# A change to a kernel

A Trainium2 kernel in raw Bass. Each change is traced through the code before it is run; then its result is given, and at the end why.

## The inputs

From the reference program:

~~~python
D_MODEL = 1024
BATCH = 1
SEQ = 512
DEPTH = 1
DEC_BATCH = 8
DEC_SEQ = 8
PAST_LEN = 4096
PAGE_SIZE = 128
HG_HEADS = 8
HG_DK = D_MODEL // HG_HEADS
HG_DV = HG_DK
HG_WIDTH = HG_HEADS * HG_DK
HG_CHUNK = 32
NSA_HEADS = 16
NSA_HD = D_MODEL // NSA_HEADS
NSA_KV_HEADS = 4
NSA_GROUP = NSA_HEADS // NSA_KV_HEADS
NSA_WIDTH = NSA_HEADS * NSA_HD
KV_WIDTH = NSA_KV_HEADS * NSA_HD
N_NSA_BRANCH = 3
CMP_BLOCK = 32
SEL_BLOCK = 64
SEL_TOPK = 8
WINDOW = 512
Q_BLOCK = 128
SEL_Q_BLOCK = 64
FORCE_BONUS = 1.0e4
ATT_SCALE = NSA_HD ** -0.5
N_BRANCH = 2
D_FF = 2816
CONV_W = 3
EPS = 1e-6
NEG = -1e30
IN_SPLITS = (HG_WIDTH,) * 4 + (NSA_WIDTH,) + (KV_WIDTH,) * 6 + (NSA_HEADS * N_NSA_BRANCH, N_BRANCH * D_MODEL)
IN_COLS = sum(IN_SPLITS)
IN_OFFSETS = [int(o) for o in np.cumsum(IN_SPLITS)[:-1]]
kernel_name = 'hybrid_hgrn2_nsa_convffn_step'
_drawn_inputs = setup_inputs
def setup_inputs(seed: int = 0) -> dict:
    key = jax.random.key(seed)
    ks = jax.random.split(key, 24)
    f32 = jnp.float32
    n_pages = PAST_LEN // PAGE_SIZE
    n_used = DEC_BATCH * n_pages
    n_pool = (5 * n_used + 3) // 4
    wb = min(WINDOW, PAST_LEN)
    nrm = lambda k, shape, s: jax.random.normal(k, shape, f32) * s
    page_table = jax.random.permutation(ks[0], n_pool)[:n_used].reshape(DEC_BATCH, n_pages).astype(jnp.int32)
    return {
        'x_prompt': nrm(ks[1], (BATCH, SEQ, D_MODEL), 1.0),
        'x_sample': nrm(ks[2], (DEC_BATCH, DEC_SEQ, D_MODEL), 1.0),
        'cache_cmp_kv': nrm(ks[3], (DEPTH, n_pool, PAGE_SIZE, 2, NSA_KV_HEADS, NSA_HD), 1.0),
        'cache_sel_kv': nrm(ks[4], (DEPTH, n_pool, PAGE_SIZE, 2, NSA_KV_HEADS, NSA_HD), 1.0),
        'page_table': page_table,
        'state_win_kv': nrm(ks[5], (DEPTH, DEC_BATCH, wb, 2, NSA_KV_HEADS, NSA_HD), 1.0),
        'state_hgrn': nrm(ks[6], (DEPTH, DEC_BATCH, HG_HEADS, HG_DK, HG_DV), 0.5),
        'state_conv': nrm(ks[7], (DEPTH, DEC_BATCH, CONV_W - 1, 2 * D_FF), 1.0),
        'w_in': nrm(ks[8], (DEPTH, D_MODEL, IN_COLS), D_MODEL ** -0.5),
        'hg_lb_logits': nrm(ks[9], (DEPTH + 1, HG_WIDTH), 0.1),
        'hg_norm_g': 1.0 + nrm(ks[10], (DEPTH, HG_DV), 0.05),
        'w_out': nrm(ks[11], (DEPTH, D_MODEL, D_MODEL), D_MODEL ** -0.5),
        'w_up': nrm(ks[12], (DEPTH, D_MODEL, 2 * D_FF), D_MODEL ** -0.5),
        'conv_w': nrm(ks[13], (DEPTH, CONV_W, 2 * D_FF), 0.5),
        'conv_b': nrm(ks[14], (DEPTH, 2 * D_FF), 0.01),
        'w_down': nrm(ks[15], (DEPTH, D_FF, D_MODEL), D_FF ** -0.5),
        'g_pre_mix': 1.0 + nrm(ks[16], (DEPTH, D_MODEL), 0.05),
        'g_post_mix': 1.0 + nrm(ks[17], (DEPTH, D_MODEL), 0.05),
        'g_pre_ffn': 1.0 + nrm(ks[18], (DEPTH, D_MODEL), 0.05),
        'g_post_ffn': 1.0 + nrm(ks[19], (DEPTH, D_MODEL), 0.05),
    }
def setup_inputs(seed=0):
    import zlib
    import numpy as np
    out = dict(_drawn_inputs(seed))
    spreads = {}
    factors = {'conv_b': 6.082}
    for name, (base, spread) in spreads.items():
        noise = np.random.default_rng([zlib.crc32(name.encode()), seed]).standard_normal(out[name].shape)
        drawn = base * np.exp(spread * noise) if base else spread * noise
        out[name] = __import__('jax').numpy.asarray(drawn.astype(out[name].dtype))
    for name, factor in factors.items():
        out[name] = (out[name] * factor).astype(out[name].dtype)
    return out
~~~

## The kernel

This version passes the check below. Parts that the changes do not touch are left out, as marked.

~~~python
import numpy as np
import concourse.bass as bass
from concourse import mybir
from contextlib import ExitStack
F32 = mybir.dt.float32
BF16 = mybir.dt.bfloat16
U32 = mybir.dt.uint32
I32 = mybir.dt.int32
ALU = mybir.AluOpType
ACT = mybir.ActivationFunctionType
AX = mybir.AxisListType
P = 128
D = 1024
T = 512
SB = 8
ST = 8
S = SB * ST
N = T + S
NHF = N // 2
KD = D // P
PT = T // P
TT = PT + 1
# ... lines 23 to 32 left out
NPG = 32
# ... lines 34 to 57 left out
B_NG = B_NQ + 4
B_MG = B_NG + 1
# ... lines 60 to 63 left out
PGC = 4
NPC = NPG // PGC
NC = NPC + 2
LAG = NC + 6
K_POOL = (0, 1, 2)
KAHEAD, VAHEAD = 4, 3
NKR, NVR = 6, 5
def wait(eng, semaphore, value):
    if value > 0:
        eng.wait_ge(semaphore, value)
def build(nc, x_p, x_s, cache_c, cache_s, ptab, win_kv, st_hg, st_cv, w_in, lb_lg, hg_g, w_out, w_up,
# ... lines 75 to 77 left out
    with ctx:
# ... lines 79 to 90 left out
        scanm = sb("scanm", [P, N])
# ... lines 92 to 130 left out
        def view(n, start=None):
            a = at[0] if start is None else start
            at[0] = a + n
            assert at[0] <= M, (at[0], M)
            return mem[:, a:a + n]
        hT = view(KD * N).rearrange("p (k n) -> p k n", n=N)
        a_ohg = at[0]
        ohg = view(KD * N).rearrange("p (k n) -> p k n", n=N)
        wring = view(NSLOT * KD * WB)
        wslot = [wring[:, s * KD * WB:(s + 1) * KD * WB] for s in range(NSLOT)]
# ... lines 141 to 149 left out
        qb, gb, eb, rb, fb, xb = [[view(N) for _ in range(2)] for _ in range(6)]
        vt = [view(TT * P).rearrange("p (i c) -> p i c", c=P) for _ in range(2)]
        vm = [view(CPT * P).rearrange("p (c v) -> p c v", v=P) for _ in range(PT)]
# ... lines 153 to 157 left out
        dec = [view(NCH + SB) for _ in range(2)]
        st = view((NCH + 1) * P).rearrange("p (c v) -> p c v", v=P)
        s0s = [view(SB * P).rearrange("p (b v) -> p b v", v=P) for _ in range(2)]
        s1s = view(SB * P).rearrange("p (b v) -> p b v", v=P)
        at[0] = a_h
        xt = [view(D) for _ in range(TT)]
        xn = [view(D) for _ in range(2)]
# ... lines 165 to 168 left out
        onsa = view(KD * N).rearrange("p (k n) -> p k n", n=N)
        kT = view(4 * N).rearrange("p (b g n) -> p b g n", b=2, g=2)
# ... lines 171 to 174 left out
        a_d = at[0]
        nqT = view(KD * N).rearrange("p (k n) -> p k n", n=N)
        pr = [[view(T) for _ in range(2)] for _ in range(2)] + [[view(T), scanm[:, 0:T]]]
        pT = [[view(T).rearrange("p (j t) -> p j t", t=P) for _ in range(2)] for _ in range(2)]
# ... lines 179 to 181 left out
        at[0] = a_d
# ... lines 183 to 185 left out
        nr = NSLOT * KD * WB // (PGC * KV)
        ering = [wring[:, s * PGC * KV:(s + 1) * PGC * KV].rearrange("p (g c) -> p g c", c=KV)
                 for s in [(B_MG % NSLOT * (nr // NSLOT) + i) % nr for i in range(nr)]]
        ering += [view(PGC * KV).rearrange("p (g c) -> p g c", c=KV) for _ in range(NKR + NVR - len(ering))]
        kTs = [view(2 * PGC * P).rearrange("p (g n) -> p g n", g=2) for _ in range(2)]
        pTs = [view(PGC * P).rearrange("p (j q) -> p j q", q=P)]
        kring, vring = ering[0:NKR], ering[NKR:]
# ... lines 193 to 198 left out
        psm, psg, pscT = view(P), view(P), [view(P) for _ in range(2)]
        pair, imp, imr, pen32 = view(NSB), view(NSB + 1), view(NSB + 1), view(NSB + 1)
        penq = [view(NSB + 1) for _ in range(2)]
        assert at[0] <= a_d
        a_x1 = a_kvt - SB * 2 * KV
        at[0] = a_x1
        x1 = view(TT * D).rearrange("p (i c) -> p i c", c=D)
        gqm, gqf = view(D), view(D)
        a_f = at[0]
        xr = [view(D) for _ in range(2)]
        hn = [view(D) for _ in range(2)]
        assert at[0] <= a_r
        at[0] = a_r + KD * N
# ... lines 212 to 218 stand in the diff
        EXT = EXS + SB * (ST + 2)
        ext = [[view(EXT) for _ in range(2)] for _ in range(2)]
        CVW = EXT - 2
        cva = [[view(EXT) for _ in range(2)] for _ in range(2)]
        sge = [view(EXT) for _ in range(2)]
        cog = [view(2 * (2 + 2 * SB)) for _ in range(2)]
        NCO = 2 + 2 * SB
        cvx = view(2 * FF)
        cvi, cvo = cvx[0:2 * SB, :], cvx[32:32 + NCO, :]
        tw = [view(KD // 2 * NHF, a_ohg + q * KD // 2 * NHF).rearrange("p (k n) -> p k n", n=NHF) for q in range(4)]
# ... lines 229 to 235 left out
        s4m = weights4(junk2[:, 0:4 * P])
# ... lines 237 to 240 left out
        ps = ctx.enter_context(nc.psum_tensor("ps", [P, 8, 512], F32))
# ... lines 242 to 316 left out
        pg_k = [sem(f"pg_k{i}") for i in range(NKR)]
        pg_g = [sem(f"pg_g{i}") for i in range(NKR)]
        pg_v = [sem(f"pg_v{i}") for i in range(NVR)]
        ek_ok = sem("ek_ok")
# ... lines 321 to 343 left out
        ons_ok = sem("ons_ok")
        mge_ok = sem("mge_ok")
        mp = sem("mp")
        mg_a = sem("mg_a")
        mg_v = sem("mg_v")
        ms_ok = sem("ms_ok")
        mt_ok = sem("mt_ok")
        u_hT = sem("u_hT")
# ... lines 352 to 379 left out
        def wcols(b):
# ... lines 381 to 394 left out
            if b < B_MG:
                return [(s[:, 0:KD * NH * BR].rearrange("p (k c) -> p k c", c=NH * BR),
                         w_in3[:, :, O_NG:O_NG + NH * BR])]
            if b < B_WO:
                o = O_MG + WB * (b - B_MG)
# ... lines 400 to 416 left out
        def pu(u):
            return ps[:, 2 * (u % 2):2 * (u % 2) + 2, 0:NHF]
        def halves(v):
            return v.rearrange("p (a n) -> p a n", a=2)
        def block_used(b):
# ... lines 422 to 427 left out
            if b < B_MG:
                return proj, U_NG + 1
            if b < B_WO:
                return mp, 7 * (b - B_MG) + 7
# ... lines 432 to 440 left out
        def hquads():
            return hT[:, 0:4, 0:NHF], hT[:, 0:4, NHF:N], hT[:, 4:8, 0:NHF], hT[:, 4:8, NHF:N]
        NPR = T - NHF
        def ext_n1(e):
            return e[:, 2 + NHF:2 + T], e[:, EXS:EXT].rearrange("p (b t) -> p b t", t=ST + 2)[:, :, 2:2 + ST]
        def n1_parts(v):
            return v[:, 0:NPR], v[:, NPR:NHF].rearrange("p (b t) -> p b t", t=ST)
# ... lines 448 to 453 left out
        STEPS = [(i, gp, r, br) for i in range(PT) for gp in range(2) for r in range(R) for br in range(2)]
# ... lines 455 to 459 left out
        def lands(ring, pages, window):
            n = []
            for kq in range(SB * (NPC + 1)):
                n.append((n[kq - ring] if kq >= ring else 0) + 16 * (pages if kq % (NPC + 1) < NPC else window))
            return n
        kland, gland = lands(NKR, PGC - len(K_POOL), 1), lands(NKR, len(K_POOL), 0)
        vland = lands(NVR, PGC, 1)
        def v_used(kq):
            bb, cc = divmod(kq - NVR, NPC + 1)
            return NC * bb + cc + 1
# ... lines 470 to 472 left out
        def _(sp):
            def weights(b):
                if b >= NSLOT:
                    sp.wait_ge(*block_used(b - NSLOT))
                for dst, src in wcols(b):
                    sp.dma_start(dst, src).then_inc(w_in_s[b % NSLOT], 16)
# ... lines 479 to 482 left out
            for k, a in enumerate((g_pm, g_pf)):
# ... lines 484 to 488 left out
            weights(0)
            weights(1)
# ... lines 491 to 493 left out
            for b in range(2, B_MG):
                weights(b)
# ... lines 496 to 501 left out
            def e_load(kq, what, pages):
                b, c = divmod(kq, NPC + 1)
                ring, sems = ((kring, pg_k), (vring, pg_v))[what]
                slot, signal = ring[kq % len(ring)], sems[kq % len(ring)]
                if c == NPC:
# ... lines 507 to 522 left out
            for s in range(NC * SB + LAG):
                b, c = divmod(s + KAHEAD, NC)
                if b < SB and c <= NPC:
                    kq = b * (NPC + 1) + c
                    if kq >= KAHEAD:
                        wait(sp, ek_ok, kq - NKR + 1)
                        e_load(kq, 0, K_SP)
                b, c = divmod(s + VAHEAD - LAG, NC)
                if 0 <= b < SB and c <= NPC:
                    kq = b * (NPC + 1) + c
# ... lines 533 to 541 stand in the diff
            sp.wait_ge(ons_ok, 1)
            sp.dma_start(gqm, g_qm.to_broadcast([P, D])).then_inc(par_in, 16)
            sp.dma_start(gqf, g_qf.to_broadcast([P, D])).then_inc(par_in, 16)
            sp.dma_start(cvi, st_cv.rearrange("l b w c -> (l b w) c")).then_inc(cvi_in, 16)
            for b in range(B_MG + NKR // 2 + 1, B_UP):
                weights(b)
            for i in range(TT):
                wait(sp, x1_ok, i - 1)
                sp.dma_start(xr[i % 2][0:TR[i], :], xrows(i)).then_inc(xr_in[i % 2], 16)
            for b in range(B_UP, B_ALL):
                weights(b)
# ... lines 553 to 564 left out
        def _(pool):
# ... lines 566 to 584 left out
            c(g.memset(scanm[:, T:N].rearrange("p (c t) -> p c t", t=ST)[:, :, 0:1], 0.0))
# ... lines 586 to 598 left out
            def gather(n):
                for _ in range(n):
# ... lines 601 to 641 left out
            def e_gather(kq):
                b, c = divmod(kq, NPC + 1)
                for j in K_POOL:
                    i = b * NPG + c * PGC + j
                    pool.indirect_dma_start(kring[kq % NKR][:, j, :], None, pool_rows,
                                            bass.IndirectOffsetOnAxis(sidx[:, i:i + 1], 0)).then_inc(pg_g[kq % NKR], 16)
# ... lines 648 to 650 left out
            for m, (i, gp, r, br) in enumerate(STEPS):
# ... lines 652 to 658 left out
            for s in range(NC * SB + LAG):
                b, c = divmod(s + KAHEAD, NC)
                if b < SB and c < NPC:
                    kq = b * (NPC + 1) + c
                    if kq >= KAHEAD:
                        wait(pool, ek_ok, kq - NKR + 1)
                        e_gather(kq)
            pool.wait_ge(es_ok, NC * SB)
            for q in range(KD):
                b = B_MG + q
# ... lines 669 to 672 left out
                g.tensor_tensor(s1m[q % 2], a21, a22, ALU.add).then_inc(ms_ok, 1)
# ... lines 674 to 679 left out
            def sums_w(j):
# ... lines 681 to 685 left out
                g.tensor_tensor(s1w[j % 2], a21, a22, ALU.add).then_inc(sw_s, 1)
# ... lines 687 to 713 left out
        def _(act):
            a = nc.scalar
            n_a = [0]
            def link(ins):
                ins.then_inc(a_dn, 1)
                n_a[0] += 1
                act.wait_ge(a_dn, n_a[0])
# ... lines 721 to 736 left out
            def h_sig(h, k, buf):
# ... lines 738 to 741 left out
                a.activation(halves(buf[h % 2]), pu(u), ACT.Sigmoid).then_inc(eq_ok, 1)
            def h_ef(h):
# ... lines 744 to 746 left out
                a.activation(halves(eb[h % 2]), pu(u), ACT.Sigmoid, scale=-1.0).then_inc(ef_ok, 1)
# ... lines 748 to 751 left out
            def h_v(h):
# ... lines 753 to 756 left out
                a.activation(vt[h % 2][0:S, PT, :], ps[0:S, b0 + 1, 0:P], ACT.Copy).then_inc(vt_ok, 1)
# ... lines 758 to 763 left out
            def h_ktok(h):
# ... lines 765 to 767 left out
                a.activation(ktok_s[0:S, :], ps[0:S, 6, 0:P], ACT.Copy).then_inc(ktok_ok, 1)
            def h_osq(h):
                act.wait_ge(o_ok, h + 1)
                a.activation(fb[h % 2][:, 0:T], ps[:, 7, :], ACT.Square)
                a.activation(fb[h % 2][:, T:N], ps[:, 6, 192:192 + S], ACT.Square).then_inc(osq_ok, 1)
            def h_rs(h):
# ... lines 774 to 776 left out
                link(a.activation(halves(q), ps[:, 4:6, 0:NHF], ACT.Ln, scale=1.0 / P, bias=epsc[:, :]))
                a.activation(q, q, ACT.Exp, scale=-0.5).then_inc(ors_ok, 1)
            def kv_rows(u):
                p, k = divmod(u - U_KV, 5)
                unit(u)
                if k < 4:
                    c0, i = (2 * p + k // 2) * KV, 2 * (k % 2)
                    ins = a.activation(kvt[:, i:i + 2, c0:c0 + KV], ps[:, 2 * (u % 2):2 * (u % 2) + 2, 0:KV], ACT.Copy)
                else:
                    for e in range(2):
                        c0 = (2 * p + e) * KV
                        ins = a.activation(kvt[0:S, PT, c0:c0 + KV], ps[64 * e:64 * e + S, 2 * (u % 2), 0:KV], ACT.Copy)
# ... lines 789 to 817 left out
            for k, (op, os) in enumerate(((cmp_p, cmp_s), (sel_p, sel_s), (win_p, None))):
# ... lines 819 to 827 left out
            for u in range(U_KT, U_CM):
                br, gp = divmod(u - U_KT, 2)
                unit(u)
                a.activation(kT[:, br, gp, 0:T], ps[:, 2 * (u % 2), :], ACT.Copy)
                a.activation(kT[:, br, gp, T:N], ps[:, 2 * (u % 2) + 1, 0:S], ACT.Copy).then_inc(kT_ok, 1)
            for u in range(U_NQ, U_NG):
                unit(u)
                a.activation(halves(nqT[:, u - U_NQ, :]), pu(u), ACT.Copy, scale=SCALE).then_inc(nq_ok, 1)
            unit(U_NG)
            for i in range(TT):
                ins = a.activation(gate[0:TR[i], i, :], ps[0:TR[i], 2 * (U_NG % 2), i * NH * BR:(i + 1) * NH * BR], ACT.Sigmoid)
# ... lines 839 to 842 left out
            def c_evac(i):
# ... lines 844 to 846 left out
                a.activation(pcT[i % 2], ps[:, 7, :].rearrange("p (g t) -> p g t", t=P), ACT.Copy).then_inc(cpT_ok, 1)
            c_exp(0)
            for n in range(NU + TLAG):
# ... lines 850 to 858 left out
                if m >= 0:
# ... lines 860 to 864 left out
                    a.activation(pT[m % 2][0][:, 0:i + 1, :], ps[:, 4, 0:(i + 1) * P].rearrange("p (j t) -> p j t", t=P),
                                 ACT.Copy).then_inc(pT_ok[0], 1)
                if n % NQ == NQ - 3 and n < NU - 3:
                    c_exp(n // NQ + 1)
            def e_c2(b):
                act.wait_ge(c1_ok, b + 1)
                a.activation(kcs, cbank[:, 0:2 * P].rearrange("p (g n) -> p g n", g=2), ACT.Copy, scale=1.0 / CB).then_inc(c2_ok, 1)
# ... lines 872 to 874 left out
            def e_c7(b):
                act.wait_ge(c7_ok, b + 1)
                if b >= 2:
                    act.wait_ge(epv_ok, NC * (b - 2) + 1)
                a.activation(pscT[b % 2], cbank[:, 384:512], ACT.Copy).then_inc(c10_ok, 1)
            def e_exp(b, ks):
                for k in ks:
                    if k == 0:
                        act.wait_ge(enm_ok, b + 1)
                    for q, (o, n) in enumerate(PIECES[k]):
# ... lines 885 to 895 left out
            for s in range(NC * SB + LAG):
                b, c = divmod(s, NC)
                if b < SB and c <= NPC:
                    kq = b * (NPC + 1) + c
                    act.wait_ge(ek_ok, kq + 1)
                    if kq >= 2:
                        bb, cc = divmod(kq - 2, NPC + 1)
                        act.wait_ge(es_ok, NC * bb + cc + 1)
                    a.activation(kTs[kq % 2], ps[:, 0:2, :], ACT.Copy).then_inc(ekT_ok, 1)
                m = s - LAG
                if m >= 0:
                    bb, cc = divmod(m, NC)
# ... lines 908 to 910 left out
                    if cc < NC - 1:
                        ins = a.activation(pTs[m % 2], src, ACT.Copy)
                    else:
                        ins = a.activation(pTs[m % 2][0:S, 0:2, :], src[0:S, 0:2, :], ACT.Copy)
                    ins.then_inc(epT_ok, 1)
                if b + 1 < SB:
                    if c == 3:
                        e_c2(b + 1)
                    if c == 5:
                        e_c5(b + 1)
                    if c == 7:
                        e_c7(b + 1)
# ... lines 923 to 938 stand in the diff
                w = WSEQ.index(("wo", i)) % 4
                act.wait_ge(wo_ok, i + 1)
                if i < PT:
                    link(a.activation(junk2[0:n].rearrange("p (a c) -> p a c", a=2), ps[0:n, 2 * w:2 * w + 2, :], ACT.Square,
                                      accum_out=st_ss[0:n, 1, i:i + 1]))
                else:
                    a.activation(wtail[0:S, 0:512], ps[0:S, 2 * w, :], ACT.Copy)
                    link(a.activation(wtail[0:S, 512:D], ps[64:64 + S, 2 * w, :], ACT.Copy))
                    link(a.activation(junk2[0:n], wtail[0:n], ACT.Square, accum_out=st_ss[0:n, 1, i:i + 1]))
                factor(n, st_ss[0:n, 1, i:i + 1], st_rs[0:n, 1, i:i + 1])
                act.wait_ge(x1_ok, i + 1)
                link(a.activation(junk2[0:n], x1[0:n, i, :], ACT.Square, accum_out=st_ss[0:n, 2, i:i + 1]))
                factor(n, st_ss[0:n, 2, i:i + 1], st_rs[0:n, 2, i:i + 1])
            act.wait_ge(hT_ok, 2 * TT)
            for x in range(2):
                for y in range(2):
                    a.activation(ext[x][y][:, 0:2], ones[:, 0:2], ACT.Copy, scale=0.0)
            def f_out(j):
                act.wait_ge(cot_ok, j + 1)
                a.activation(cvo.rearrange("p (a c) -> p a c", a=2)[:, :, j * P:(j + 1) * P],
                             ps[0:NCO, 6 + j % 2, 0:2 * P].rearrange("p (a c) -> p a c", a=2), ACT.Copy).then_inc(cvo_ok, 1)
# ... lines 960 to 963 left out
            def sigmoid(j):
                act.wait_ge(cnv_ok, j + 1)
                a.activation(sge[j % 2][:, 0:CVW], cva[j % 2][0][:, 0:CVW], ACT.Sigmoid).then_inc(sg_ok, 1)
            act.wait_ge(cin_ok, 1)
            for j in range(NF):
# ... lines 969 to 971 left out
                for x in range(2):
                    es = ext[j % 2][x][:, EXS:EXT].rearrange("p (b t) -> p b t", t=ST + 2)
                    a.activation(es[:, :, 0:2], hist(j, x).rearrange("p (b w) -> p b w", w=2), ACT.Copy)
                act.wait_ge(pp, 7 * j + 1)
                a.activation(e0[:, 2:2 + NHF], ps[:, 0, 0:NHF], ACT.Copy).then_inc(up_a, 1)
# ... lines 977 to 980 left out
                a.activation(e0[:, 2:2 + NHF], ps[:, 0, 0:NHF], ACT.Copy).then_inc(up_a, 1)
# ... lines 982 to 991 left out
            for h in range(2):
                for i in range(TT):
# ... lines 994 to 997 left out
                    if i == PT:
                        rows = fo[0:n, i, :] if h == 0 else ftail[0:n]
                        a.activation(rows[:, 0:256], ps[0:n, bank, 0:256], ACT.Copy)
                        link(a.activation(rows[:, 256:512], ps[64:64 + n, bank, 0:256], ACT.Copy))
                        k = 0 if h == 0 else 3
                        a.activation(junk3[0:n, 0:512], rows, ACT.Square, accum_out=st_ss[0:n, k, i:i + 1]).then_inc(fo_ok, 1)
                    elif h == 0:
                        a.activation(junk3[0:n, 0:512], ps[0:n, bank, :], ACT.Square, accum_out=st_ss[0:n, 0, i:i + 1])
                        a.activation(fo[0:n, i, :], ps[0:n, bank, :], ACT.Copy).then_inc(fo_ok, 1)
# ... lines 1007 to 1012 left out
        def _(dve):
# ... lines 1014 to 1018 left out
            def link(ins):
                mark(ins)
                dve.wait_ge(v_dn, n_v[0])
# ... lines 1022 to 1032 left out
            def tile_out(i, pairn, gcol, count):
# ... lines 1034 to 1036 left out
                v.tensor_tensor(hT[:, :, i * P:i * P + n], src, par[:, gcol:gcol + 8].unsqueeze(2).to_broadcast([P, KD, n]),
# ... lines 1038 to 1047 left out
            link(v.tensor_scalar(ptf[:, :], ptf[:, :], 32.0, q8f[:, 0:1], ALU.mult, ALU.add))
            link(v.tensor_copy(q4f[:, :], q4i[:, :]))
            link(v.tensor_copy(ptc, ptb))
            v.tensor_scalar(sidx[:, :], ptc, 2.0 * P, q4f[:, 0:1], ALU.mult, ALU.add)
            for q in range(8):
                ins = v.tensor_scalar(pidx[:, :, q], ptf[:, :], float(q), None, ALU.add)
            ins.then_inc(idx_ok, 1)
            dve.wait_ge(actc, 1)
            link(v.tensor_tensor(lbt[:, 0, :], lbt[:, 1, :], lbt[:, 2, :], ALU.add))
            link(v.reciprocal(lbt[:, 0, :], lbt[:, 0, :]))
            link(v.tensor_tensor(lb[:, :], lbt[:, 1, :], lbt[:, 0, :], ALU.mult))
            link(v.tensor_scalar(oml[:, :], lb[:, :], -1.0, 1.0, ALU.mult, ALU.add))
# ... lines 1060 to 1066 left out
            v.tensor_scalar(cpen[:, :, :], cm01[:, :, :], -NEG, NEG, ALU.mult, ALU.add)
            v.tensor_reduce(rmat[:, :], ident[:, :].rearrange("p (g r t) -> p g t r", g=G, r=R), AX.X, ALU.add)
# ... lines 1069 to 1083 left out
            def rowsum(n):
                for _ in range(n):
# ... lines 1086 to 1095 left out
                    else:
                        link(ins)
                        link(v.tensor_tensor(acc[:, 0:4 * KV], acc[:, 0:4 * KV], acc[:, 4 * KV:8 * KV], ALU.add))
                        v.tensor_tensor(cmt[:, b, :], acc[:, 0:2 * KV], acc[:, 2 * KV:4 * KV], ALU.add).then_inc(cg_used, 1)
# ... lines 1100 to 1153 left out
            def head_out(h):
# ... lines 1155 to 1159 left out
                v.tensor_tensor(ohg[:, h, :], q, gb[h % 2], ALU.mult).then_inc(ohg_ok, 1)
# ... lines 1161 to 1224 left out
            def heads_out(m):
                i, gp, r, _ = STEPS[m]
# ... lines 1227 to 1229 left out
                v.tensor_copy(onsa[p0:p0 + 64, h // 2, i * P:(i + 1) * P], ps[0:64, 6, 0:P])
                v.tensor_copy(onsa[p0:p0 + 64, h // 2 + 2, i * P:(i + 1) * P], ps[64:128, 6, 0:P]).then_inc(on_ok, 1)
# ... lines 1232 to 1264 left out
            def e_c6(b):
# ... lines 1266 to 1271 left out
                v.tensor_tensor(pair, pv2[:, :, 0], pv2[:, :, 1], ALU.add).then_inc(c6_ok, 1)
            def e_c8(b):
# ... lines 1274 to 1279 left out
                link(v.tensor_scalar(imp[0:q, 0:1], cbank[0:q, 0:1], BONUS, None, ALU.add))
# ... lines 1281 to 1288 left out
            def e_scale(b, pieces):
                for k in pieces:
                    for q, (a, n) in enumerate(PIECES[k]):
# ... lines 1292 to 1294 left out
            def e_out(b):
                dve.wait_ge(epv_ok, NC * (b + 1))
# ... lines 1297 to 1308 left out
            for s in range(NC * SB + LAG + 1):
                b, c = divmod(s, NC)
                w = sc[b % 2]
                m = s - LAG - 1
                if m >= 0 and m % NC == NC - 1:
                    e_out(m // NC)
                if s == NC * SB + 7:
                    dve.wait_ge(et_ok, NC * (SB - 1))
                    link(v.tensor_tensor(mtw[0], b12, b11, ALU.subtract))
                if s == NC * SB + 8:
                    v.tensor_tensor(mtw[1], b22, mtw[0], ALU.subtract).then_inc(mt_ok, 1)
                if s == NC * SB + 9:
                    v.tensor_tensor(mtw[2], b22, b12, ALU.subtract)
                    dve.wait_ge(mt_ok, 1)
                if s == NC * SB + 10:
                    v.tensor_tensor(mtw[3], b21, mtw[1], ALU.subtract).then_inc(mt_ok, 1)
                if b < SB:
                    x = est[:, b % 2, :]
                    dve.wait_ge(es_ok, s + 1)
                    if b >= 2:
                        dve.wait_ge(et_ok, s - 2 * NC + 1)
                    dve.wait_ge(v_dn, n_v[0])
                    bank = ps[:, 2 + s % 2, :]
                    if c < NPC:
                        link(v.tensor_tensor(w[:, c * 512:(c + 1) * 512].rearrange("p (s k) -> p s k", k=SELB),
                                             bank.rearrange("p (s k) -> p s k", k=SELB),
                                             penq[b % 2][:, 8 * c:8 * c + 8].unsqueeze(2).to_broadcast([P, 8, SELB]), ALU.add))
                        v.tensor_reduce(x[:, c:c + 1], w[:, c * 512:(c + 1) * 512], AX.X, ALU.max).then_inc(esc_ok, 1)
                    elif c == NPC:
                        v.tensor_tensor(w[:, SELW:SELW + ST], bank[:, 0:ST], pen8[:, 1, :], ALU.add)
                        link(v.tensor_copy(w[:, SELW + ST:SELW + WIN], bank[:, ST:WIN]))
                        v.tensor_reduce(x[:, 10:11], w[:, SELW:SELW + WIN], AX.X, ALU.max).then_inc(esc_ok, 1)
                    else:
                        mark(v.tensor_tensor(w[:, NPG * P:SELW], bank[:, 0:S], pnew[:, b, :], ALU.add))
                        link(v.tensor_tensor(w[:, SELW + WIN:SCW], bank[:, S:2 * S], pnew[:, b, :], ALU.add))
# ... lines 1344 to 1348 left out
                if c == 4 and 0 < b <= SB:
                    y = est[:, (b - 1) % 2, :]
                    dve.wait_ge(eex_ok, b)
                    link(v.tensor_reduce(y[:, 20:21], y[:, 14:19], AX.X, ALU.add))
# ... lines 1353 to 1359 left out
                    if c == 4:
                        e_c4(b + 1)
                    if c == 5:
                        e_c6(b + 1)
                    if c == 7:
                        e_c8(b + 1)
                    if c == 9:
                        e_c10(b + 1)
            def swapped():
# ... lines 1369 to 1404 stand in the diff
                    n = TR[i]
                    w = WSEQ.index(("wo", i)) % 4
                    dve.wait_ge(rs_ok, TT + 2 * i + 1)
                    dve.wait_ge(xr_in[i % 2], 16 * (i // 2 + 1))
                    wait(dve, xtr_ok, TT + i - 1)
                    hv = hn[i % 2][0:n]
                    wo = ps[0:n, 2 * w:2 * w + 2, :] if i < PT else wtail[0:n].rearrange("p (a c) -> p a c", a=2)
                    link(v.scalar_tensor_tensor(hv.rearrange("p (a c) -> p a c", a=2), wo,
                                                st_rs[0:n, 1, i:i + 1], gqm[0:n].rearrange("p (a c) -> p a c", a=2), ALU.mult, ALU.mult))
                    v.tensor_tensor(x1[0:n, i, :], hv, xr[i % 2][0:n], ALU.add).then_inc(x1_ok, 1)
# ... lines 1415 to 1425 left out
            def gated(j):
# ... lines 1427 to 1432 left out
                v.tensor_tensor(gT[:, j, T:N].rearrange("p (b t) -> p b t", t=ST), s3, b3, ALU.mult).then_inc(g_ok, 1)
            for j in range(NF):
                e0, e1 = ext[j % 2]
                p6, p5, p4 = [ps[:, q, 0:NHF] for q in (1, 2, 3)]
                u2, c22 = ext_n1(e0), ext_n1(e1)
                p1, u3 = e0[:, 2:2 + NHF], e1[:, 2:2 + NHF]
# ... lines 1439 to 1441 left out
                for o, x, y in zip(u2, n1_parts(p1), n1_parts(p6)):
                    ins = v.tensor_tensor(o, x, y, ALU.add)
# ... lines 1444 to 1447 left out
                v.tensor_tensor(u3, p1, p6, ALU.add).then_inc(up_v, 1)
                dve.wait_ge(up_v, 5 * j + 2)
                for o, x, y in zip(c22, n1_parts(u3), n1_parts(p5)):
                    ins = v.tensor_tensor(o, x, y, ALU.add)
# ... lines 1452 to 1454 left out
                v.tensor_tensor(u3, u3, p4, ALU.add).then_inc(up_v, 1)
                dve.wait_ge(pp, 7 * j + 7)
                for o, y in zip(u2, n1_parts(p5)):
                    ins = v.tensor_tensor(o, o, y, ALU.add)
                ins.then_inc(up_v, 1)
                for x in (1, 0):
                    dve.wait_ge(tap_ok, 2 * j + 2 - x)
                    for q in (1, 2):
                        e, o = ext[j % 2][x][:, q:q + CVW], cva[j % 2][x][:, 0:CVW]
                        k = x * NF + j
                        ins = v.scalar_tensor_tensor(o, e, cpar[:, q, k:k + 1], o, ALU.mult, ALU.add)
# ... lines 1466 to 1471 left out
            def half_sums(i):
                n = TR[i]
                dve.wait_ge(fo_ok, TT + i + 1)
                v.tensor_tensor(st_ss[0:n, 3, i:i + 1], st_ss[0:n, 3, i:i + 1], st_ss[0:n, 0, i:i + 1], ALU.add).then_inc(ssum_ok, 1)
            half_sums(0)
            for i in range(TT):
# ... lines 1478 to 1481 left out
                for h in range(2):
                    src = fo[0:n, i, :] if h == 0 else ps[0:n, (TT + i) % 8, :] if i < PT else ftail[0:n]
                    link(v.scalar_tensor_tensor(ftmp[0:n, :], src, st_rs[0:n, 3, i:i + 1], gqf[0:n, h * 512:(h + 1) * 512], ALU.mult, ALU.mult))
                    ins = v.tensor_tensor(x1[0:n, i, h * 512:(h + 1) * 512], x1[0:n, i, h * 512:(h + 1) * 512], ftmp[0:n, :], ALU.add)
# ... lines 1486 to 1491 left out
        def _(pe):
            t = nc.tensor
            def weights(b):
                pe.wait_ge(w_in_s[b % NSLOT], landed[b])
            def banks_free(u):
# ... lines 1497 to 1517 left out
                else:
                    pe.wait_ge(mge_ok, o - U_MG + 1)
            def feature(u, lhs):
                banks_free(u)
                for a in range(2):
                    for k in range(KD):
                        mm = t.matmul(ps[:, 2 * (u % 2) + a, 0:NHF], lhs(k), hT[:, k, a * NHF:(a + 1) * NHF],
                                      start=(k == 0), stop=(k == KD - 1))
                mm.then_inc(proj, 1)
            def rows(u, k3, b):
                banks_free(u)
                w = wslot[b % NSLOT].rearrange("p (k c) -> p k c", c=WB)
                for a, i in enumerate(range(2 * k3, min(2 * k3 + 2, TT))):
                    n = TR[i]
                    for k in range(KD):
                        mm = t.matmul(ps[0:n, 2 * (u % 2) + a, 0:WB], hT[:, k, i * P:i * P + n], w[:, k, :],
                                      start=(k == 0), stop=(k == KD - 1))
# ... lines 1535 to 1538 left out
            def head_unit(h, k):
                u = b = 4 * h + k
                weights(b)
# ... lines 1542 to 1573 left out
            def h_keys(h):
# ... lines 1575 to 1579 left out
                t.transpose(ps[0:S, 6, 0:P], e[:, T:N], ident[:, :]).then_inc(ktr_ok, 1)
                for i in range(PT):
                    t.matmul(ps[:, 5, i * P:(i + 1) * P], e[:, i * P:(i + 1) * P], x[:, i * P:(i + 1) * P], start=True, stop=True)
                t.matmul(ps[0:S, 6, 128:128 + S], e[:, T:N], x[:, T:N], start=True, stop=True).then_inc(at_ok, 1)
# ... lines 1584 to 1774 left out
            def e_values(m):
                bb, cc = divmod(m, NC)
# ... lines 1777 to 1784 left out
                if cc <= NPC:
                    vq = bb * (NPC + 1) + cc
                    pe.wait_ge(pg_v[vq % NVR], vland[vq])
                if cc <= NPC:
# ... lines 1789 to 1792 left out
                rows_in = P if cc <= NPC else S
                for j, gp, values in parts:
                    mm = t.matmul(obank[gp * S:(gp + 1) * S, 0:P], pTs[m % 2][0:rows_in, j, gp * S:(gp + 1) * S], values,
                                  start=False, stop=(cc == NC - 1 and j == 1), skip_group_check=True)
# ... lines 1797 to 1804 left out
            for s in range(NC * SB + LAG):
                b, c = divmod(s, NC)
                m = s - LAG
                bb, cc = divmod(m, NC)
                keys = b < SB and c <= NPC
                kq = b * (NPC + 1) + c
                if keys:
                    pe.wait_ge(pg_k[kq % NKR], kland[kq])
                    pe.wait_ge(pg_g[kq % NKR], gland[kq])
                    wait(pe, ekT_ok, kq)
                    for gp in range(2):
                        for j in range(PGC):
                            mm = t.transpose(ps[:, gp, j * P:(j + 1) * P], kring[kq % NKR][:, j, gp * P:(gp + 1) * P], ident[:, :])
                    mm.then_inc(ek_ok, 1)
                if m >= 0:
                    pe.wait_ge(epn_ok, NP * bb + min(cc // 2, NP - 1) + 1)
                    wait(pe, epT_ok, m - 1)
                    if cc < NC - 1:
                        o = cc * 512 if cc < NPC else SELW
                        for j in range(PGC):
                            mm = t.transpose(ps[:, 4 + m % 2, j * P:(j + 1) * P], sc[bb % 2][:, o + j * P:o + (j + 1) * P], ident[:, :])
                    else:
                        for j, o in enumerate((NPG * P, SELW + WIN)):
# ... lines 1828 to 1831 left out
                if b < SB:
                    wait(pe, esc_ok, s - 1)
                    for gp in range(2):
# ... lines 1835 to 1839 left out
                        else:
                            for br in range(2):
                                mm = t.matmul(out[:, br * S:(br + 1) * S], qbd[:, b, gp, :], kT[:, br, gp, T:N], start=True, stop=True)
# ... lines 1843 to 1852 left out
            e_values(NC * SB - 1)
# ... lines 1854 to 1860 left out
            def product(bank, lhs, rhs, first, count):
                for k in range(KD // 2):
                    mm = t.matmul(ps[:, bank, 0:NHF], lhs[:, k, :], rhs[:, k, :], start=(first and k == 0),
                                  stop=(k == KD // 2 - 1), skip_group_check=True)
                mm.then_inc(count, 1)
            b11, b12, b21, b22 = hquads()
            pe.wait_ge(ekT_ok, SB * (NPC + 1))
            pe.wait_ge(esc_ok, NC * SB)
            for q in range(KD):
                weights(B_MG + q)
                a11, a12, s3m, a22 = wquads(B_MG + q)
                wait(pe, mg_a, 2 * q)
# ... lines 1873 to 1875 left out
                wait(pe, mg_v, 5 * (q - 1) + 2)
                product(1, s2m[q % 2], mtw[1], True, mp)
                wait(pe, mg_v, 5 * (q - 1) + 5)
                product(2, s1m[q % 2], mtw[0], True, mp)
                pe.wait_ge(mg_a, 2 * q + 1)
                product(0, a12, b21, False, mp)
                pe.wait_ge(ms_ok, 4 * q + 3)
                pe.wait_ge(mt_ok, 2)
                pe.wait_ge(mg_v, 5 * q + 1)
                product(1, s3m, mtw[2], False, mp)
                wait(pe, mg_v, 5 * (q - 1) + 4)
                product(3, a22, mtw[3], True, mp)
                pe.wait_ge(ms_ok, 4 * q + 4)
                pe.wait_ge(mg_v, 5 * q + 3)
# ... lines 1890 to 1896 stand in the diff
                for j in range(NF):
                    for x in range(2):
                        mm = t.transpose(hist(j, x), cvi[:, x * FF + j * P:x * FF + (j + 1) * P], ident[0:2 * SB, 0:2 * SB])
                mm.then_inc(cin_ok, 1)
            for idx, (what, i) in enumerate(WSEQ):
                w = idx % 4
                if idx >= 4:
                    ww, j = WSEQ[idx - 4]
                    pe.wait_ge(x1_ok if ww == "wo" else hT_ok, j + 1 if ww == "wo" else TT + j + 1)
                n = TR[i]
                if what == "tr":
                    pe.wait_ge(xn_ok, TT + i + 1)
                    transposes(i, w, hn[i % 2])
                    continue
# ... lines 1911 to 1922 stand in the diff
            def cot(j):
                pe.wait_ge(cog_ok, j + 1)
                wait(pe, cvo_ok, j - 1)
                for x in range(2):
                    mm = t.transpose(ps[0:NCO, 6 + j % 2, x * P:(x + 1) * P], cog[j % 2][:, x * NCO:(x + 1) * NCO], ident[:, :])
                mm.then_inc(cot_ok, 1)
            pe.wait_ge(hT_ok, 2 * TT)
            pe.wait_ge(cvi_in, 16)
            for j in range(NF):
                weights(B_UP + j)
# ... lines 1933 to 1957 left out
            for h in range(2):
                if h == 1:
                    pe.wait_ge(cvo_ok, NF)
                for q, (k0, nk) in enumerate(DN_T):
                    b = B_DN + h * len(DN_T) + q
                    weights(b)
                    ws = wslot[b % NSLOT].rearrange("p (k c) -> p k c", c=512)
                    steps = [(k, i) for k in range(k0, k0 + nk) for i in range(TT)]
                    if h == 1 and q == len(DN_T) - 1:
                        steps.sort(key=lambda x: x[1])
                    for k, i in steps:
# ... lines 1969 to 1976 left out
                        else:
                            for e in range(2):
                                mm = t.matmul(ps[64 * e:64 * e + S, bank, 0:256], gT[:, k, T:N], ws[:, k - k0, 256 * e:256 * e + 256],
# ... lines 1980 to 1989 left out
def kernel(**inputs):
# ... lines 1991 to 1998 left out
    for i, shape in enumerate(_OUTS):
# ... lines 2000 to 2003 left out
~~~

## The check

Each version is built for the chip and then run in the instruction-level simulator with its race detector on. The run must end, and the outputs must be finite and agree with the reference within bounds. A version can fail by a data race, a semaphore race, a deadlock, NaN or inf, wrong values, a read of memory that it has not written, or a refusal by the build. The simulator fills memory that was never written with NaN and refuses most reads of bytes that still belong to an earlier tile.

## Change 1, to the kernel above

~~~diff
--- before.py
+++ after.py
@@ -212,7 +212,9 @@
         mgb = [view(N) for _ in range(2)]
         junk2 = view(D)
         wtail = view(D)
-        mtw = [view(KD // 2 * NHF, a_d + q * KD // 2 * NHF).rearrange("p (k n) -> p k n", n=NHF) for q in range(4)]
+        mgb += [view(N) for _ in range(2)]
+        p1b = junk2[:, 4 * P:4 * P + NHF]
+        mtw = [view(KD // 2 * NHF, a_d + P + q * KD // 2 * NHF).rearrange("p (k n) -> p k n", n=NHF) for q in range(4)]
         at[0] = a_f
         gT = view(NF * N).rearrange("p (j n) -> p j n", n=N)
         EXS = 2 + T
@@ -533,9 +535,10 @@
                     if kq >= NVR:
                         sp.wait_ge(epv_ok, v_used(kq))
                     e_load(kq, 1, list(range(PGC)))
-            sp.wait_ge(ek_ok, SB * (NPC + 1))
-            for b in range(B_MG, B_MG + NKR // 2):
-                weights(b)
+                if s == NC * SB:
+                    sp.wait_ge(ek_ok, SB * (NPC + 1))
+                    for b in range(B_MG, B_MG + NKR // 2):
+                        weights(b)
             sp.wait_ge(epv_ok, NC * SB)
             weights(B_MG + NKR // 2)
             sp.wait_ge(eo_ok, SB)
@@ -923,16 +926,17 @@
                 if c < 4 and 0 < b <= SB:
                     e_exp(b - 1, [c] if c < 3 else [3, 4])
             for q in range(KD):
+                m0, m1 = mgb[2 * (q % 2):2 * (q % 2) + 2]
                 act.wait_ge(mp, 7 * q + 1)
-                wait(act, u_hT, 2 * q)
-                a.activation(mgb[0][:, 0:NHF], ps[:, 0, 0:NHF], ACT.Copy).then_inc(mg_a, 1)
+                wait(act, mg_v, 5 * (q - 1) + 2)
+                a.activation(p1b, ps[:, 0, 0:NHF], ACT.Copy).then_inc(mg_a, 1)
                 act.wait_ge(mp, 7 * q + 4)
-                act.wait_ge(mg_v, 5 * q + 2)
-                a.activation(mgb[0][:, 0:NHF], ps[:, 0, 0:NHF], ACT.Sigmoid).then_inc(mg_a, 1)
+                wait(act, u_hT, 2 * (q - 1))
+                a.activation(m0[:, 0:NHF], ps[:, 0, 0:NHF], ACT.Sigmoid).then_inc(mg_a, 1)
                 act.wait_ge(mg_v, 5 * q + 4)
-                a.activation(mgb[1], mgb[1], ACT.Sigmoid).then_inc(mge_ok, 1)
+                a.activation(m1, m1, ACT.Sigmoid).then_inc(mge_ok, 1)
                 act.wait_ge(mg_v, 5 * q + 5)
-                a.activation(mgb[0][:, NHF:N], mgb[0][:, NHF:N], ACT.Sigmoid).then_inc(mge_ok, 1)
+                a.activation(m0[:, NHF:N], m0[:, NHF:N], ACT.Sigmoid).then_inc(mge_ok, 1)
             a.preload_act_table_set("natural_log_exp_and_others")
             for i in range(TT):
                 n = TR[i]
@@ -1369,36 +1373,43 @@
                 dve.wait_ge(sw_ok, 1)
                 v.tensor_copy(onsa[:, :, T:N].rearrange("p k (b t) -> p b k t", t=ST),
                               cbank.rearrange("p (b k t) -> p b k t", k=KD, t=ST)).then_inc(ons_ok, 1)
-            m0, m1 = mgb
+            def merged(q, x):
+                n, m = 2 * q + 1 - x, mgb[2 * (q % 2) + x]
+                j = (2 * q + x) % KD
+                dve.wait_ge(mge_ok, n + 1)
+                if x == 0:
+                    dve.wait_ge(mg_a, 2 * q + 2)
+                if q < KD // 2:
+                    v.tensor_tensor(ohg[:, j, :], ohg[:, j, :], m, ALU.mult).then_inc(u_hT, 1)
+                else:
+                    if q == KD // 2 and x == 1:
+                        dve.wait_ge(ons_ok, 1)
+                        dve.wait_ge(u_hT, KD)
+                    link(v.tensor_tensor(m, onsa[:, j, :], m, ALU.mult))
+                    v.tensor_tensor(ohg[:, j, :], ohg[:, j, :], m, ALU.add).then_inc(u_hT, 1)
             for q in range(KD):
+                m0, m1 = mgb[2 * (q % 2):2 * (q % 2) + 2]
                 p6, p5, p4 = [ps[:, i, 0:NHF] for i in (1, 2, 3)]
-                p1, u2, u3, c22 = m0[:, 0:NHF], m0[:, NHF:N], m1[:, 0:NHF], m1[:, NHF:N]
+                u2, u3, c22 = m0[:, NHF:N], m1[:, 0:NHF], m1[:, NHF:N]
                 dve.wait_ge(mg_a, 2 * q + 1)
                 dve.wait_ge(mp, 7 * q + 2)
-                v.tensor_tensor(u2, p1, p6, ALU.add).then_inc(mg_v, 1)
+                v.tensor_tensor(u2, p1b, p6, ALU.add).then_inc(mg_v, 1)
+                if q >= 1:
+                    merged(q - 1, 1)
+                    merged(q - 1, 0)
                 if q == 1:
                     swapped()
                 dve.wait_ge(mp, 7 * q + 5)
-                v.tensor_tensor(u3, p1, p6, ALU.add).then_inc(mg_v, 1)
+                v.tensor_tensor(u3, p1b, p6, ALU.add).then_inc(mg_v, 1)
                 dve.wait_ge(mg_v, 5 * q + 2)
                 v.tensor_tensor(c22, u3, p5, ALU.add).then_inc(mg_v, 1)
                 dve.wait_ge(mp, 7 * q + 6)
                 v.tensor_tensor(u3, u3, p4, ALU.add).then_inc(mg_v, 1)
+                if q == KD - 1:
+                    merged(q, 1)
                 dve.wait_ge(mp, 7 * q + 7)
                 v.tensor_tensor(u2, u2, p5, ALU.add).then_inc(mg_v, 1)
-                for n, (x, m) in enumerate(((1, m1), (0, m0))):
-                    j = (2 * q + x) % KD
-                    dve.wait_ge(mge_ok, 2 * q + n + 1)
-                    if x == 0:
-                        dve.wait_ge(mg_a, 2 * q + 2)
-                    if q < KD // 2:
-                        v.tensor_tensor(ohg[:, j, :], ohg[:, j, :], m, ALU.mult).then_inc(u_hT, 1)
-                    else:
-                        if q == KD // 2 and x == 1:
-                            dve.wait_ge(ons_ok, 1)
-                            dve.wait_ge(u_hT, KD)
-                        link(v.tensor_tensor(m, onsa[:, j, :], m, ALU.mult))
-                        v.tensor_tensor(ohg[:, j, :], ohg[:, j, :], m, ALU.add).then_inc(u_hT, 1)
+            merged(KD - 1, 0)
             dve.wait_ge(par_in, 16 * 6)
             for i in range(TT + 1):
                 if i < TT:
@@ -1890,7 +1901,6 @@
                 product(2, s4m, b22, False, mp)
                 if q == 0:
                     swap()
-            pe.wait_ge(u_hT, 2 * KD)
             def cin():
                 pe.wait_ge(cvi_in, 16)
                 pe.wait_ge(hT_ok, TT + PT - 1)
@@ -1911,12 +1921,15 @@
                 for b in range(B_WO, B_UP):
                     if i == 0:
                         weights(b)
-                steps = [(a, k) for a in range(2) for k in range(KD)] if i < PT else [(a, k) for k in range(KD) for a in range(2)]
+                order = [0, 1, 2, 3, 4, 5, 7, 6]
+                steps = [(a, k) for a in range(2) for k in order] if i < PT else [(a, k) for k in order for a in range(2)]
                 for a, k in steps:
+                    if i == 0 and a == 0 and k in (0, 7, 6):
+                        pe.wait_ge(u_hT, 2 * KD - (2 if k == 0 else k - 6))
                     ws = wslot[(B_WO + k // 2) % NSLOT].rearrange("p (k c) -> p k c", c=D)
                     out = ps[:, 2 * w + a, :] if i < PT else ps[64 * a:64 * a + S, 2 * w, :]
                     mm = t.matmul(out, ohg[:, k, i * P:i * P + n], ws[:, k % 2, a * 512:(a + 1) * 512],
-                                  start=(k == 0), stop=(k == KD - 1))
+                                  start=(k == 0), stop=(k == order[-1]))
                 mm.then_inc(wo_ok, 1)
                 if i == PT:
                     cin()
~~~

### Trace

1. Hunks in order.
- H1: `mgb` grows to four views of N words; `p1b` is `junk2[:, 512:800]`; each `mtw[q]` starts P words later.
- H2: on SP, `wait_ge(ek_ok, 72)` and `weights(B_MG..B_MG+2)` move into the s loop at s = 80.
- H3: ACT merge loop: slot pair `2*(q%2)`, Copy into `p1b`, new waits on `mg_v` and `u_hT`, wait `mg_v >= 5q+2` removed.
- H4: DVE: `merged(q, x)` runs one trip later; `p1b` replaces `p1`.
- H5: PE loses `wait_ge(u_hT, 16)`.
- H6: PE: k order 0..5, 7, 6, with staged `u_hT` waits.

2. Constants: N = 576, NHF = 288, KD = 8, NPC = 8, NC = 10, LAG = 16; the s loop runs 0..95 on SP, PE and ACT, and 0..96 on DVE.

3. Space. `at[0]` grows by 1152 words. `mtw[3]` sets `at[0] = a_d + 128 + 4608` under `assert at[0] <= M`. M is left out, so no total can be formed. `junk2` keeps its address, because the new views follow `wtail`.

4. What lay under `mtw` before, and what lies under it now? From `a_d`, `nqT` takes 4608 words, exactly the four old `mtw`. The new range is a_d+128 .. a_d+4736, so the last 128 words of `mtw[3]` cover `pr[0][0][:, 0:128]`. That buffer belongs to the STEPS phase, which ends before the sample loop.

5. A second layout starts at `at[0] = a_d`, with lines 183 to 185 left out; `sc` is not defined in any printed line. The DVE writes:
- s = 87: `mtw[0]`, after `wait_ge(et_ok, 70)`
- s = 88, 89, 90: `mtw[1]`, `mtw[2]`, `mtw[3]`, with no further wait on PE

6. Can those writes meet a live `sc`? PE transposes `sc[bb % 2]` for m = 0..79, at s = 16..95. The DVE wait `et_ok >= s - 2*NC + 1` before it rewrites `sc[b%2]` shows one `et_ok` per step m. So `et_ok >= 70` covers m ≤ 69, batches 0 to 6: `sc[0]` is free. Batch 7 is read from `sc[1]` at PE s = 86..95, and no wait before s = 87..90 covers the reads from s = 87 on.

7. Width of `sc`. `SELW` lies past `NPG*P = 4096`, where `w[:, NPG*P:SELW]` takes `bank[:, 0:S]`, so SELW = 4160. Then come WIN = 512 and a last S = 64, giving SCW = 4736. The wait at s = 87 frees `sc[0]` just before `mtw` is written, so `mtw` overlays it. With `sc[0]` at `a_d`, it ends at a_d+4736, which equals 128 + 4608. The shifted `mtw` ends exactly at the end of `sc[0]` and stays off `sc[1]`. The placement line itself is left out; the printed sizes fit to the word.

8. `p1b` against `s4m = weights4(junk2[:, 0:4*P])`: words 0..511 against 512..799, disjoint, and 800 ≤ D.
- First write: ACT Copy at q = 0, after `mp >= 1`.
- Reads: DVE after `mg_a >= 2q+1`, giving `mg_v` 5q+1 and 5q+2.
- Next write waits `mg_v >= 5(q-1)+2`: q = 1 waits 2, q = 7 waits 32. Both reads are covered.
- The later `Square` into `junk2[0:n]` follows `wo_ok`, which follows `u_hT = 16`, after the last read.

9. Removed ACT wait `mg_v >= 5q+2`. It protected `p1` in `mgb[0][:, 0:NHF]` from the Sigmoid. The Sigmoid now writes `m0[:, 0:NHF]`, which DVE does not read before `merged`, and that waits `mg_a >= 2q+2`. The ACT read of bank 0 still waits `mp >= 7q+4`, and PE rewrites bank 0 after `mg_a >= 2q`. The consecutive Copy and Sigmoid write different bytes.

10. Order of `u_hT`: merged(0,1) = 1, merged(0,0) = 2 in trip 1; merged(q,1) = 2q+1, merged(q,0) = 2q+2; merged(6,·) = 13, 14 in trip 7; merged(7,1) = 15; merged(7,0) = 16. ACT trip q waits `u_hT >= 2(q-1)`: q = 2 waits 2, the last reader of pair 0; q = 7 waits 12, merged(5,0). The slot is free at each Sigmoid.

11. DVE reuse of a slot: does `u2 = m0[:, NHF:N]` of trip q overtake the read by merged(q-2, 0) in trip q-1? DVE waits `mg_a >= 2q+1`. That Copy is issued on ACT after the trip q-1 waits `mg_v >= 5(q-1)+5`, an increment that follows merged(q-2, ·) on the in-order DVE queue. ACT's in-place Sigmoids of trip q-2 are covered by the `mge_ok` waits in merged. `u3` and `c22` come later still.

12. Deadlock test, trip q. DVE's merged(q-1,1) needs `mge_ok >= 2q-1` and merged(q-1,0) needs `2q`; ACT gives both after `mg_v >= 5(q-1)+5`, already posted. ACT's wait for `u_hT >= 2(q-1)` is posted in DVE trip q-1, before ACT's trip q begins. At q = 7, merged(7,1) needs `mge_ok >= 15`, given after `mg_v >= 39`, the instruction just before; ACT needs `mp >= 53` and `u_hT >= 12` first, both met. merged(4,1) waits `u_hT >= 8`, posted in trip 4, and `ons_ok` from trip 1. PE's merge waits name only `mg_a`, `mg_v`, `ms_ok` and `mt_ok`, with counts unchanged.

13. Values: j = (2q+x) % 8 and the slot `2*(q%2)+x` match what trip q wrote. Each DVE instruction has at most one PSUM input.

14. H5 and H6. Final writes of `ohg`: j = 0..5 by `u_hT = 14`, j = 7 at 15, j = 6 at 16. Waits: k = 0 gives 14, k = 7 gives 16-1 = 15, k = 6 gives 16. Each matches. `start` is on k = 0, first in `order`.

15. The removed wait also guarded PSUM. Does the first `wo` matmul hit a bank still in use? With w = 0 for the first entry (`WSEQ` is left out), a = 0 writes bank 0 after `u_hT >= 14`. The last reader of bank 0 is ACT's q = 7 Sigmoid. PE's last product follows `mg_v >= 38`, which does not involve that Sigmoid. `u_hT = 14` comes from merged(6,0), which waits `mg_a >= 14` and, earlier in trip 7, `mg_a >= 15`, the Copy only. The Sigmoid posts `mg_a = 16`. It follows `mp >= 53`, reads `ps[:, 0, 0:NHF]`, and the first `u_hT` value behind it is 15, through `mge_ok >= 15`. So the k = 0..5 matmuls into bank 0 wait on nothing that follows that read, unless a PE wait in lines 1873 to 1875 or `ms_ok` carries it; the printed PE waits reach only `mg_a >= 2q+1 = 15`. `weights(B_WO..B_WO+3)` depend through `block_used` on `mp` at most. By the Trainium skill, "PSUM — Partial Sum Buffer", a TensorE write beside a ScalarE read of one bank and quadrant is a collision.

16. Other values of w. Bank 2 (w = 1) is read by `u2 += p5` after `mp >= 56`, covered only at `u_hT = 16`, so it would race as well.

17. H2. `ek_ok = 72` is posted at PE s = 78, which needs K loads issued by SP s = 74; PE's value loads up to then are issued by SP s < 80. No cycle. The three blocks overwrite the K ring, freed by that wait, as the kept `epv_ok` wait guards the fourth.

18. Forecast. Steps 7 to 14 and 17 close. Step 15 does not: the first `wo` accumulation into bank 0 is unordered against ACT's q = 7 Sigmoid read, on every schedule. A data race on PSUM is expected first.

Verdict before the run: it fails with a data race (chance of passing: 14 in 100).

### Result

The version failed with a data race.

~~~text
PsumBankConflict: PSUM bank conflict (core 0): PE WRITE(ps) and the earlier Activation READ(ps) both use PSUM bank 0, partitions 0-31, and nothing orders them: the earlier instruction is Activation instruction #654 and engine PE is only synchronized with Activation instructions through #653.
Prior Instruction I-6451 : ACT Activation wait:S[u_hT]>=12 out=[dt.float32@mem_set+36992:[[48892, 128], [1, 288]]] in=[dt.float32@ps_set:[[4096, 128], [1, 288]], 0, 1, 0] func=ActivationFunctionType.Sigmoid  update:S[mg_a]++1
Current Instruction I-16690 :  PE Matmult wait:S[u_hT]>=14 out=[dt.float32@ps_set:[[4096, 128], [1, 512]]] in=[dt.float32@mem_set+15360:[[48892, 128], [1, 512]], dt.float32@mem_set+4608:[[48892, 128], [1, 128]]] start_tensor_calc=True stop_tensor_calc=False tile_size=(128, 128) tile_position=(0, 0) 
~~~

## Trying a fix

Step 15 found it: `Activation READ` #654 is the q = 7 Sigmoid (`S[u_hT]>=12`, posting `mg_a` 16); `PE WRITE` is the first `wo` matmul after `u_hT>=14`, synchronized only through #653. H6's first wait is too weak; waiting `mg_a >= 16` supplies the order without waiting for `merged(7, 1)`.

~~~diff
--- before.py
+++ after.py
@@ -1925,4 +1925,6 @@
                 steps = [(a, k) for a in range(2) for k in order] if i < PT else [(a, k) for k in order for a in range(2)]
                 for a, k in steps:
+                    if i == 0 and a == 0 and k == 0:
+                        pe.wait_ge(mg_a, 2 * KD)
                     if i == 0 and a == 0 and k in (0, 7, 6):
                         pe.wait_ge(u_hT, 2 * KD - (2 if k == 0 else k - 6))
~~~

The Sigmoid posts `mg_a` 16, the last of two counts per trip, so bank 0 is free before its first `wo` write. It needs `mp >= 53` and `u_hT >= 12`, both posted without this PE wait, so no cycle arises. Bank 1 and later entries follow the kept `u_hT >= 16`. A later fault, hidden by the stop, in left-out `WSEQ` or in memory reused after the merge remains the main risk. Chance of passing: 87 in 100.

The patched version passed the check.

The run confirms that ordering the first `wo` matmul behind `mg_a` = 16 cures the race; the patched version was not run on a chip. The wait adds no more order than bank 0 needs. It gives up any overlap of the k = 0..5 matmuls with the q = 7 Sigmoid, while the staged `u_hT` waits stay. No other printed place needs the same mend. The moved loads and shifted `mtw` were not tested alone.

## Why change 1 failed

Two engines on one PSUM bank and quadrant need a semaphore between them, as the message and the Trainium skill, "PSUM — Partial Sum Buffer", say. The removed `pe.wait_ge(u_hT, 2 * KD)` gave that order for every PSUM read of the merge loop. On a chip the run would go wrong whenever the two overlap (not run): that page reports an error status and wrong reads, and a matmul landing first would overwrite the Sigmoid's input.

The trace in hindsight. Step 15 decided it. The failing run settles its doubts: w = 0 for the first entry, and no left-out PE wait carries the Sigmoid. Step 16 treated bank 2 only as another value of w; with w = 0 that case does not arise, and later entries are already behind `u_hT >= 16`. Steps 3, 4, 6, 7 and 17 rested on left-out lines (M, the end of the STEPS phase, the `et_ok` count, the place of `sc`, the sizes of the ring slots); the patched version keeps the shifted `mtw` and the moved loads, and it passes, which clears them for the check. The last sentence of step 12 is false as written: `weights(B_MG + q)` also makes PE wait on `w_in_s`, and from q = 4 on SP issues those loads only after `ons_ok`, which DVE posts in trip 1. No printed wait up to that point needs those loads, so the missed waits close no cycle.

To carry over. When one late wait before a matmul phase is split into earlier staged waits on its SBUF operands, list the PSUM banks those matmuls write. For each bank and quadrant, check that before the first write there a wait still reaches an increment at or behind the last access, read or write, of ScalarE and of VectorE.
